# A change to a kernel

A Trainium2 kernel in raw Bass. Each change is traced through the code before it is run; then its result is given, and at the end why.

## The inputs

From the reference program:

~~~python
D_MODEL = 1024
BATCH = 1
SEQ = 1024
DEPTH = 2
DEC_BATCH = 8
DEC_SEQ = 8
PAST_LEN = 4096
PAGE_SIZE = 128
N_META = 16
W_A = D_MODEL // 4
W_B = D_MODEL // 4
W_C = D_MODEL // 2
D_MIX = W_A + W_B + W_C
H_A = 4
BW_A = W_A // H_A
CONV_W = 4
LRU_C = 8.0
HD_B = 64
H_B = W_B // HD_B
LORA_W = 32
LORA_A = 32
GN_EPS = 64e-5
H_C = 8
V_DIM = W_C // H_C
NOPE_DIM = 64
ROPE_DIM = 32
Q_RANK = D_MODEL // 4
KV_RANK = D_MODEL // 4
ROPE_THETA = 10000.0
Q_BLOCK = 128
ATTN_SCALE = (NOPE_DIM + ROPE_DIM) ** -0.5
DN_ALPHA = (2 * DEPTH) ** 0.25
DN_BETA = (8 * DEPTH) ** -0.25
_SEG = (W_A, W_A, W_B, W_B, Q_RANK, KV_RANK, ROPE_DIM, W_C)
D_IN = sum(_SEG)
SPLIT_IDX = tuple(int(i) for i in np.cumsum(_SEG)[:-1])
F32 = jnp.float32
NEG_INF = -1e30
kernel_name = 'hymba_rglru_rwkv7_mla_step'
~~~

The reference program's inputs, by name, type and shape:

~~~text
x_prompt: float32 [1, 1024, 1024]
x_sample: float32 [8, 8, 1024]
cache_ckv: float32 [2, 320, 128, 256]
cache_krope: float32 [2, 320, 128, 32]
state_conv: float32 [2, 8, 3, 256]
state_lru: float32 [2, 8, 256]
state_shift: float32 [2, 8, 256]
state_wkv: float32 [2, 8, 4, 64, 64]
page_table: int32 [8, 32]
meta_tokens: float32 [16, 1024]
w_in: float32 [2, 1024, 2080]
conv_w: float32 [2, 4, 256]
conv_b: float32 [2, 256]
lru_wr: float32 [2, 4, 64, 64]
lru_br: float32 [2, 256]
lru_wi: float32 [2, 4, 64, 64]
lru_bi: float32 [2, 256]
lru_lambda: float32 [2, 256]
rk_mix: float32 [2, 5, 256]
rk_wr: float32 [2, 256, 256]
rk_wk: float32 [2, 256, 256]
rk_wv: float32 [2, 256, 256]
rk_w0: float32 [2, 256]
rk_w1: float32 [2, 256, 32]
rk_w2: float32 [2, 32, 256]
rk_a0: float32 [2, 256]
rk_a1: float32 [2, 256, 32]
rk_a2: float32 [2, 32, 256]
rk_kk: float32 [2, 256]
rk_ka: float32 [2, 256]
rk_rk: float32 [2, 4, 64]
rk_gn_g: float32 [2, 256]
rk_gn_b: float32 [2, 256]
q_norm: float32 [2, 256]
kv_norm: float32 [2, 256]
w_uq: float32 [2, 256, 768]
w_uk: float32 [2, 256, 8, 64]
w_uv: float32 [2, 256, 8, 64]
w_out: float32 [2, 1024, 1024]
ln_g: float32 [2, 1024]
ln_b: float32 [2, 1024]
~~~

## The kernel

This version passes the check below. Parts that the changes do not touch are left out, as marked.

~~~python
from contextlib import ExitStack
import numpy as np
import concourse.bass as bass
from concourse import mybir
F32 = mybir.dt.float32
I32 = mybir.dt.int32
U32 = mybir.dt.uint32
ALU = mybir.AluOpType
ACT = mybir.ActivationFunctionType
AX = mybir.AxisListType.X
P = 128
DEPTH = 2
D = 1024
DK = D // P
N_META, SEQ = 16, 1024
TP = N_META + SEQ
NB, TS = 8, 8
NS = NB * TS
T = TP + NS
NG = 3
G = T // NG
GP = TP - 2 * G
WA = 256
CW = 4
LRU_C = 8.0
H_B, HD = 4, 64
LORA = 32
GN_EPS = 64e-5
H_C, NOPE, ROPE, VD = 8, 64, 32, 64
R = 256
PAGE, N_PAGES, N_POOL = 128, 32, 320
PAST = PAGE * N_PAGES
SCALE = (NOPE + ROPE) ** -0.5
ALPHA = (2 * DEPTH) ** 0.25
NEG = -1e30
Z_TILES = ["ua0", "ua1", "kr", "ckv0", "ckv1", "cq0", "cq1", "ub0", "ub1",
           "g0", "g1", "g2", "g3", "g4", "g5", "g6", "g7"]
Z_W = [64 if z == "kr" else P for z in Z_TILES]
Z_AT = [sum(Z_W[:i]) for i in range(len(Z_W))]
Z_COLS = sum(Z_W)
Z_LOADS = [0, 1, 3, 7, 12, 17]
N_ZL = len(Z_LOADS) - 1
CH = 32
RT_P = -(-TP // P)
RT = RT_P + NB * CH // P
RROWS = RT * P
RS0 = RT_P * P
PF = {}
for _n, _w in (("conv_w", 2 * CW), ("conv_b", 2), ("br", 2), ("bi", 2), ("lam", 2), ("mix", 10),
               ("qn", 2), ("kvn", 2)):
    PF[_n] = sum(w for _, w in PF.values()), _w
NPF = sum(w for _, w in PF.values())
PR = ["w0", "a0", "kk", "ka", "rk", "gn_g", "gn_b"]
C_ID, C_MX, C_ME, C_MS, C_MI, C_B32, C_ONE, C_GT, C_CAUS = range(9)
C_SQ = 9 * P
C_ROPE = C_SQ
# ... lines 57 to 63 stand in the diff
    i = np.arange(P)[:, None]
    j = np.arange(P)[None, :]
    s, d = i % CH, np.arange(CH)[None, :]
    sq = [i == j,
          np.concatenate([(s < d) & (s // 16 == d // 16), s <= d, s < d, s <= d], axis=1),
          np.concatenate([s // 16 < d // 16, s == d, 0 * (s + d), 0 * (s + d)], axis=1),
          (i < j) & (i // 32 == j // 32),
          (i <= j) & (i // 32 == j // 32),
          i // 32 == j // 32,
          i >= 0 * j,
          (i > j) & (i // 32 == j // 32)]
    for n, m in enumerate(sq):
        c[:, n * P:(n + 1) * P] = m
    c[:, C_CAUS * P:C_SQ] = np.where(j <= i, 0.0, NEG)
    half = ROPE // 2
    inv = np.power(np.float32(10000.0), np.float32(-2.0) * np.arange(half, dtype=np.float32) / np.float32(ROPE))
    pos = np.concatenate([np.arange(TP), np.tile(PAST + np.arange(TS), NB)]).astype(np.float32)
    ang = (pos[None, :] * inv.astype(np.float32)[:, None]).astype(np.float32).astype(np.float64)
    cos, sin = np.cos(ang), np.sin(ang)
    c[64:96, C_ROPE:C_ROPE + T] = np.concatenate([cos, cos])
    c[96:128, C_ROPE:C_ROPE + T] = np.concatenate([-sin, sin])
    row = np.arange(RROWS)
    held = (row < TP) | ((row >= RS0) & ((row - RS0) % CH < TS))
# ... lines 87 to 92 stand in the diff
    return c
WORK = 31800
def carve(work, *shapes):
    at, out = 0, []
    for shape in shapes:
        n = int(np.prod(shape))
        v = work[:, at:at + n]
        at += n
        if len(shape) == 2:
            v = v.rearrange("p (a b) -> p a b", a=shape[0])
        elif len(shape) == 3:
            v = v.rearrange("p (a b c) -> p a b c", a=shape[0], b=shape[1])
        elif len(shape) == 4:
            v = v.rearrange("p (a b c d) -> p a b c d", a=shape[0], b=shape[1], c=shape[2])
        out.append(v)
    assert at <= WORK, at
    return out
# ... lines 110 to 114 left out
def decoder(nc, consts, xT, x_tok, w_z, lru_w, pf, prow, lnrow, sconv, slru, sshift,
# ... lines 116 to 118 left out
    with ctx:
# ... lines 120 to 122 left out
        m.sconv, m.slru, m.sshift, m.swkv, m.rk_w, m.rk_w1, m.rk_w2, m.wuq = \
            sconv, slru, sshift, swkv, rk_w, rk_w1, rk_w2, wuq
        m.wuk, m.wukT, m.wuv, m.w_out, m.cache_ckv, m.cache_kr, m.pages_at = \
# ... lines 126 to 128 left out
        def sb(name, shape, dt=F32):
            return ctx.enter_context(nc.sbuf_tensor(name, shape, dt))
        m.layer_sems = []
        def sem(name, per_layer=True):
            s = ctx.enter_context(nc.semaphore(name))
            if per_layer:
                m.layer_sems.append(s.num)
            return s
        m.sem = sem
        m.psum = ctx.enter_context(nc.psum_tensor("psum", [P, 8, 512], F32))
        m.bank = [m.psum[:, i, :] for i in range(8)]
        m.const = sb("const_sb", [P, C_N])
        m.mixed = sb("mixed", [P, DK, T])
        m.ub = sb("ub", [P, 2, 1 + RROWS])
        m.cq = sb("cq", [P, 2, T])
        m.ckv = sb("ckv", [P, 2, T])
        m.kr = sb("kr", [P, T])
        m.qlat = sb("qlat", [P, 2, NB, NS])
        m.qr = sb("qr", [ROPE, NB, NS])
        m.pfs = sb("pfs", [P, NPF])
        m.work = sb("work", [P, WORK])
# ... lines 150 to 157 left out
        with nc.Block() as block:
            @block.sync
            def _(sp):
                sp.dma_start(m.const[:, :], m.consts).then_inc(s_const, 16)
# ... lines 162 to 174 left out
        with nc.Fori(0, DEPTH) as layer:
# ... lines 176 to 178 left out
            lo, hi = min(m.layer_sems), max(m.layer_sems)
            assert sorted(m.layer_sems) == list(range(lo, hi + 1))
            nc.sync.sem_clear(range(lo, hi + 1))
# ... lines 182 to 186 left out
def project_block(nc, m):
    sem, layer, const = m.sem, m.layer, m.const
# ... lines 189 to 209 left out
    CX = CW - 1
# ... lines 211 to 215 left out
    mixed, ub, ckv, cq, kr = m.mixed, m.ub, m.ckv, m.cq, m.kr
# ... lines 217 to 223 left out
    def span(g):
        return slice(g * G, (g + 1) * G)
    def smp(x):
        return x[:, TP:T].rearrange("p (s t) -> p s t", s=NB)
    with nc.Block() as block:
        @block.sync
        def _(sp):
            for i in range(N_ZL):
                a, b = Z_LOADS[i], Z_LOADS[i + 1]
                lo, hi = Z_AT[a], Z_AT[b - 1] + Z_W[b - 1]
# ... lines 234 to 382 left out
            def link(ins):
                chain[0] += 1
                ins.then_inc(s_dve, 1)
                dve.wait_ge(s_dve, chain[0])
# ... lines 387 to 469 left out
    for _s in SOLVE:
        RWKV_ORDER += [(_n, _t + _d, _k) for _n, _d, _k in [(_s, 0, 0)] + BESIDE[_s] if 0 <= _t + _d < RT]
def rwkv_block(nc, m):
    sem, layer, const = m.sem, m.layer, m.const
# ... lines 474 to 486 left out
    s_p = sem("s_p2")
# ... lines 488 to 528 left out
    ident = const[:, 0:P]
    LOGD = 0.5 * float(np.exp(-0.5))
# ... lines 531 to 562 left out
    with nc.Block() as block:
# ... lines 564 to 577 left out
            def norm(t, _):
                pool.wait_ge(s_var, t + 1)
                nc.gpsimd.tensor_tensor(mv[:, :, 3], mv[:, :, 2], half, ALU.pow).then_inc(s_gr, 1)
# ... lines 581 to 808 left out
            def take(name, after, to, done):
                def stage(t, _):
                    act.wait_ge(s_pe[name], after(t))
                    nc.scalar.copy(flat(to), bank[5][:, 0:P]).then_inc(done, 1)
                return stage
# ... lines 814 to 848 left out
        def _(dve):
            bank = m.bank
            chain, mark = [0], [0]
            def link(ins):
                chain[0] += 1
                ins.then_inc(s_dve, 1)
                dve.wait_ge(s_dve, chain[0])
# ... lines 856 to 899 left out
            def keys_decay(t, _):
                dve.wait_ge(s_p, t + 1)
# ... lines 902 to 912 left out
            def bonus_(t, _):
# ... lines 914 to 917 left out
                nc.vector.tensor_reduce(sc4, heads(rk), AX, ALU.add).then_inc(s_bon, 1)
            def prod(t, _):
# ... lines 920 to 922 left out
                both = m.psum[:, 2:4, 0:2 * P].rearrange("p b (f n) -> p b f n", f=2)
# ... lines 924 to 928 left out
                nc.vector.tensor_tensor(net.rearrange("p (b f) n -> p b f n", b=2), both[:, :, :, 0:CH],
                                        mask_e.rearrange("p (a o n) -> p a o n", a=1, o=1)
                                        .to_broadcast([P, 2, 2, CH]), ALU.mult).then_inc(s_x, 1)
                noted()
                nc.vector.transpose(flat(nd), X[:, t % 2, :, 0:CH]).then_inc(s_x, 1)
                nc.vector.tensor_tensor(z[:, 0], X[:, t % 2, :, 0:CH], four(ident_c), ALU.add).then_inc(s_x, 1)
            def turned(to, src, done):
                nc.vector.transpose(flat(to), flat(src)).then_inc(done, 1)
            def add(zi, name, k):
                dve.wait_ge(s_pe[name], k)
                src = bank[6][:, 0:P].rearrange("p (g n) -> p g n", g=H_B)
                nc.vector.tensor_tensor(z[:, zi + 1], z[:, zi], src, ALU.add).then_inc(s_z, 1)
# ... lines 941 to 958 left out
            def read(t, c):
# ... lines 960 to 962 left out
                nc.vector.tensor_tensor(
                    u[r].rearrange("p f (b j) -> p b f j", b=2),
                    m.psum[r, 0:2, 0:P].rearrange("p b (f j) -> p b f j", f=2),
                    wu[r, t % 2, :, P:2 * P].rearrange("p f (b j) -> p b f j", b=2), ALU.add).then_inc(s_u, 1)
# ... lines 967 to 974 left out
            def norm(t, _):
                dve.wait_ge(s_ob, t + 1)
                for h in range(H_B):
                    last = nc.vector.bn_stats(stats[:, h, :], ob[:, h * HD:(h + 1) * HD])
                link(last)
                for h in range(H_B):
                    last = nc.vector.bn_aggr(mv[:, h, 0:2], stats[:, h, :])
                link(last)
                nc.vector.tensor_scalar(mv[:, :, 2], mv[:, :, 1], GN_EPS, None, ALU.add).then_inc(s_var, 1)
# ... lines 984 to 987 left out
            def finish(t, _):
                dve.wait_ge(s_xh, t + 1)
                if t >= 1:
                    dve.wait_ge(s_of, t)
                link(nc.vector.tensor_tensor(on, xh, prm(5), ALU.mult))
                dve.wait_ge(s_bv, t + 1)
                nc.vector.tensor_tensor(on, on, bv[:, t % 3], ALU.add).then_inc(s_on, 1)
            def gate(t, _):
                dve.wait_ge(s_of, t + 1)
                for k in range(2):
                    src = bank[7][:, k * P:(k + 1) * P]
                    if t < RT_P:
                        n = min(P, TP - t * P)
                        y_ = m.mixed[:, 2 + k, t * P:t * P + n]
                        src = src[:, 0:n]
                    else:
                        lo = TP + (t - RT_P) * C4 * TS
                        y_ = m.mixed[:, 2 + k, lo:lo + C4 * TS].rearrange("p (s t) -> p s t", t=TS)
                        src = src.rearrange("p (s t) -> p s t", t=CH)[:, :, 0:TS]
# ... lines 1007 to 1012 left out
            dve.wait_ge(s_ld, N_LD)
            for j, i in enumerate((1, 4)):
                for k in range(2):
                    s = slice(j * LORA, (j + 1) * LORA)
                    nc.vector.tensor_scalar(wl[:, 0, k, s], w1[:, k, s], rest[:, 2 * i + k:2 * i + k + 1], None, ALU.mult)
                    last = nc.vector.tensor_scalar(wl[:, 1, k, s], w1[:, k, s], gain(i, k), None, ALU.mult)
            last.then_inc(s_fold, 1)
            dve.wait_ge(s_gnt, 1)
            nc.vector.tensor_copy(gnb, bank[4][:, 0:2 * P:P])
            run({"mix": mix, "decay": decay, "keys_norm": keys_norm, "unit": unit, "keys_decay": keys_decay,
# ... lines 1023 to 1193 stand in the diff
                        sp.dma_start(m.qrep[k][CH * a:CH * (a + 1), c // 2, (c % 2) * H_C * NS:(c % 2 + 1) * H_C * NS],
                                     m.qlat[CH * c:CH * (c + 1), k].rearrange("p b n -> p (b n)")).then_inc(m.s_qrep, 16)
            sp.wait_ge(s_qr, H_C)
            for a in range(P // CH):
                sp.dma_start(m.qrr[CH * a:CH * (a + 1)],
# ... lines 1199 to 1205 stand in the diff
                for k in range(2):
# ... lines 1207 to 1263 stand in the diff
            def link(ins):
# ... lines 1265 to 1299 stand in the diff
RING = 5
TURNS = []
for _n in range(1, UNITS + 1):
    TURNS += [("turn", _n - 1, 0), ("turn", _n - 1, 1)]
    if _n >= 5 and (_n - 5) % NW == 0:
        TURNS += [("final", (_n - 5) // NW, 0), ("final", (_n - 5) // NW, 1)]
TURNS += [("final", NU - 1, 0), ("final", NU - 1, 1)]
TURN_AT = {_j: _i for _i, _j in enumerate(TURNS)}
SW = P // CH
def sample_block(nc, m):
    sem, layer, const = m.sem, m.layer, m.const
# ... lines 1311 to 1322 left out
    s_max = sem("s_smax")
# ... lines 1324 to 1333 left out
    (pgc, pgr, kt, ktr, pr, krl, negm, alpha, lsum, lrun, mx, linv) = carve(
        m.work, (RING, 2, KEYS * R), (RING, 2, KEYS * ROPE), (2, 2, KEYS, P), (2, KEYS, CH), (KEYS * P,),
        (NS,), (NU + UNITS,), (UNITS,), (UNITS,), (NU,), (UNITS,), (NU,))
    O = m.cq[:, 0, 0:NU * R].rearrange("p (u r) -> p u r", u=NU)
    olat = m.cq[:, 1, 0:2 * H_C * NS].rearrange("p (k h n) -> p k h n", k=2, h=H_C)
    pT = m.ckv[:, :, 0:KEYS * P].rearrange("p i (j n) -> p i j n", j=KEYS)
    wuv = m.kr[:, 0:2 * H_C * VD].rearrange("p (k n) -> p k n", k=2)
# ... lines 1341 to 1345 left out
    ident = const[:, 0:P]
    qlat = m.qlat[:, :, :, :].rearrange("p k b n -> p k (b n)")
    qr = m.qr[:, :, :].rearrange("p b n -> p (b n)")
    ckv, kr = m.ckv, m.kr
    def tokens(u):
        return slice(TP + 2 * TS * u, TP + 2 * TS * (u + 1))
    def before(n):
        return negm[:, n // NW:n // NW + 1] if n % NW == 0 else negm[:, NU + n - 1:NU + n]
    with nc.Block() as block:
        @block.sync
        def _(sp):
            sp.dma_start(wuv, m.wuv[layer]).then_inc(s_wv, 16)
        @block.gpsimd
        def _(pool):
            for n in range(UNITS):
# ... lines 1361 to 1364 left out
                for s in range(2):
                    col = (2 * (n // NW) + s) * NW + n % NW
                    at = bass.IndirectOffsetOnAxis(m.pages[:, col:col + 1], 0)
                    pool.indirect_dma_start(pgc[:, n % RING, s, :], None, m.cache_ckv, at).then_inc(s_pg[n % RING], 16)
                    pool.indirect_dma_start(pgr[:, n % RING, s, :], None, m.cache_kr, at).then_inc(s_pg[n % RING], 16)
# ... lines 1370 to 1374 left out
        def _(pe):
# ... lines 1376 to 1398 left out
            def scores(n):
                for half in range(2):
                    pe.wait_ge(s_kt[half], n + 1)
                    if half == 0:
                        if n >= 1:
                            pe.wait_ge(s_e, n)
                        for a in range(SW):
                            for s in range(2):
                                r, b = slice(CH * a, CH * (a + 1)), 2 * (n // NW) + s
                                nc.tensor.matmul(m.bank[a][64 * s:64 * s + 64, 0:KEYS * CH],
                                                 qrr[r, b * NS:(b + 1) * NS], ktr[r, s].rearrange("p j n -> p (j n)"),
                                                 start=True, stop=False)
                    for c in range(SW):
                        for a in range(SW):
                            for s in range(2):
                                r, b = slice(CH * a, CH * (a + 1)), 2 * (n // NW) + s
                                last = nc.tensor.matmul(m.bank[a][64 * s:64 * s + 64, 0:KEYS * CH],
                                                        m.qrep[half][r, c // 2, (c % 2) * H_C * NS + b * NS:(c % 2) * H_C * NS + (b + 1) * NS], kt[r, half, s, :, CH * c:CH * (c + 1)],
                                                        start=False, stop=half == 1 and c == SW - 1)
                    last.then_inc(s_sc[half], 1)
            def turn(n):
                pe.wait_ge(s_e, n + 1)
                for h in range(2):
                    at = TURN_AT["turn", n, h]
                    if at >= 2:
                        pe.wait_ge(s_tne, at - 1)
                    for j in range(4):
                        last = nc.tensor.transpose(m.bank[4 + h][:, j * P:(j + 1) * P],
                                                   pr[:, (4 * h + j) * P:(4 * h + j + 1) * P], ident)
                    last.then_inc(s_tn, 1)
            def final(u):
                pe.wait_ge(s_on, u + 1)
                for k in range(2):
                    pe.wait_ge(s_tne, TURN_AT["final", u, k] - 1)
                    nc.tensor.transpose(m.bank[4 + k][:, 0:P], O[:, u, k * P:(k + 1) * P], ident).then_inc(s_tn, 1)
            def weigh(n):
                if n >= 2:
                    pe.wait_ge(s_up, n - 1)
                for j in range(KEYS):
                    if j % 4 == 0:
                        pe.wait_ge(s_tne, TURN_AT["turn", n, j // 4] + 1)
                    for s in range(2):
                        last = nc.tensor.matmul(m.bank[6 + n % 2][64 * s:64 * s + 64, 0:R],
                                                pT[:, n % 2, j, 64 * s:64 * s + 64],
                                                pgc[:, n % RING, s, j * R:(j + 1) * R], start=j == 0, stop=j == KEYS - 1)
                last.then_inc(s_pv, 1)
# ... lines 1445 to 1466 left out
        def _(act):
# ... lines 1468 to 1472 left out
            for u in range(NU):
                nc.scalar.activation(pown[:, u, :], pown[:, u, :], ACT.Exp, bias=negm[:, u:u + 1], scale=SCALE,
                                     accum_out=lrun[:, u:u + 1]).then_inc(s_owne, 1)
# ... lines 1476 to 1514 left out
            def link(ins):
                chain[0] += 1
                ins.then_inc(s_dve, 1)
                dve.wait_ge(s_dve, chain[0])
# ... lines 1519 to 1532 left out
            def maxima(n):
                dve.wait_ge(s_sc[1], n + 1)
                link(nc.vector.tensor_reduce(mx[:, n:n + 1], m.psum[:, 0:SW, 0:KEYS * CH], mybir.AxisListType.XY, ALU.max))
                nc.vector.scalar_tensor_tensor(negm[:, NU + n:NU + n + 1], mx[:, n:n + 1], -SCALE, before(n),
                                               ALU.mult, ALU.min).then_inc(s_max, 1)
# ... lines 1538 to 1576 left out
TOK_TILES = [(t * P, min(P, T - t * P)) for t in range(-(-T // P))]
def output_block(nc, m):
    sem, layer, const = m.sem, m.layer, m.const
# ... lines 1580 to 1596 left out
    ident = const[:, 0:P]
    n_t = len(TOK_TILES)
    def store(sp, t):
        lo, n = TOK_TILES[t]
# ... lines 1601 to 1663 left out
            def link(ins):
                chain[0] += 1
                ins.then_inc(s_dve, 1)
                dve.wait_ge(s_dve, chain[0])
# ... lines 1668 to 1707 left out
    ua, ga, ub, gb, cq, ckv, kr, gc = [_np.arange(a, b) for a, b in zip(seg[:-1], seg[1:])]
# ... lines 1709 to 1720 left out
        parts = [x["conv_w"][i].reshape(CW, 2, P).transpose(2, 0, 1).reshape(P, -1)]
# ... lines 1722 to 1724 left out
        return _np.concatenate(parts, axis=1)
# ... lines 1726 to 1766 left out
    ckv = r["o_ckv"].transpose(0, 3, 2, 1).reshape(L, T, R)
# ... lines 1768 to 1778 left out
~~~

## The check

Each version is built for the chip and then run in the instruction-level simulator with its race detector on. The run must end, and the outputs must be finite and agree with the reference within bounds. A version can fail by a data race, a semaphore race, a deadlock, NaN or inf, wrong values, a read of memory that it has not written, or a refusal by the build. The simulator fills memory that was never written with NaN and refuses most reads of bytes that still belong to an earlier tile.

## Change 1, to the kernel above

~~~diff
--- before.py
+++ after.py
@@ -57,7 +57,8 @@
 C_ROW = C_ROPE + T
 C_NEW = C_ROW + RT
 C_EPS = C_NEW + 2 * TS
-C_N = C_EPS + 4
+C_M8 = C_EPS + 4
+C_N = C_M8 + TP % P
 KEYS = 8
 def constants():
     c = np.zeros((P, C_N), np.float32)
@@ -87,6 +88,8 @@
     c[:, C_ROW:C_ROW + RT] = held.reshape(RT, P).T
     k = np.arange(2 * TS)[None, :]
     c[:, C_NEW:C_NEW + 2 * TS] = np.where((k // TS == i // 64) & (k % TS <= i % TS), 0.0, NEG)
+    j = np.arange(TP % P)[None, :]
+    c[:, C_M8:C_N] = np.where(j <= i % (TP % P), 0.0, NEG)
     c[:, C_EPS] = 1e-6
     c[:, C_EPS + 1] = -0.5
     c[:, C_EPS + 2] = np.arange(P) % (PAGE // KEYS)
@@ -1023,171 +1026,96 @@
                  "bonus": bonus_, "prod": prod, "n2": squares, "z1": z1, "z2": z2, "z3": z3, "zf": zf, "read": read,
                  "write": write, "norm": norm, "centre": centre, "finish": finish, "gate": gate})
 Q_TILES = [(t * P, min(P, TP - t * P)) for t in range(RT_P)]
+N_FULL = TP // P
+LAST = TP - N_FULL * P
 PAIRS = H_C // 2
+T_ORDER = [7, 0, 6, 1, 5, 2, 4, 3]
+STEPS = [(p, t) for p in range(PAIRS - 1) for t in T_ORDER] + [(PAIRS - 1, N_FULL)] + \
+        [(PAIRS - 1, t) for t in T_ORDER]
+N_STEP = len(STEPS)
+FIRST = [N_FULL * p + (p == PAIRS - 1) for p in range(PAIRS)] + [N_STEP]
+UNITS_P = [1 if t == N_FULL else 2 for _, t in STEPS]
+CHUNKS = [[(0, c) for c in range(N_FULL + 1)] if t == N_FULL else [(h, c) for h in range(2) for c in range(t + 1)]
+          for _, t in STEPS]
+GROUPS = [[c[a:a + 4] for a in range(0, len(c), 4)] for c in CHUNKS]
+START = [("q", 0, 0), ("q", 0, 1), ("q", 0, 2), ("k", 0, 0), ("k", 0, 1), ("k", 0, 2), ("lat", 0, 0),
+         ("q", 1, 0), ("q", 1, 1), ("q", 1, 2), ("lat", 1, 0)]
+START_BANK = [0, 1, 2, 3, 4, 5, 3, 0, 1, 2, 4]
+PIECES = []
+for _p in range(PAIRS):
+    _h, _s = 2 * (_p + 1), FIRST[_p]
+    if _p + 1 < PAIRS:
+        PIECES += [(_s, 0, "q", _h, 0), (_s, 1, "q", _h, 1), (_s + 1, 0, "q", _h, 2), (_s + 1, 1, "lat", _h, 0),
+                   (_s + 3, 1, "q", _h + 1, 0), (_s + 4, 0, "q", _h + 1, 1), (_s + 4, 1, "q", _h + 1, 2),
+                   (_s + 5, 0, "lat", _h + 1, 0), (_s + 5, 1, "k", _p + 1, 0), (_s + 6, 0, "k", _p + 1, 1),
+                   (_s + 6, 1, "k", _p + 1, 2)]
+    if _p >= 1:
+        PIECES += [(_s + 2, 0, "rt", _p - 1, 0), (_s + 2, 1, "norm", _p - 1, 0), (_s + 3, 0, "norm", _p - 1, 1)]
+PIECES += [(FIRST[PAIRS - 1] + 3, 1, "turn8", 0, 0), (N_STEP, 1, "rt", PAIRS - 1, 0),
+           (N_STEP + 1, 0, "norm", PAIRS - 1, 0), (N_STEP + 1, 1, "norm", PAIRS - 1, 1)]
+PIECES.sort(key=lambda x: (x[0], x[1]))
+JOBS = START + [x[2:] for x in PIECES]
+JOB_AT = {x[0:2]: len(START) + j for j, x in enumerate(PIECES)}
+ON_ACT = [sum(1 for x in JOBS[:j] if x[0] in ("q", "k", "lat", "rt")) for j in range(len(JOBS) + 1)]
+ON_DVE = [sum(1 for x in JOBS[:j] if x[0] in ("q", "norm", "turn8")) for j in range(len(JOBS) + 1)]
 def prompt_block(nc, m):
     sem, layer, const = m.sem, m.layer, m.const
+    s_wq = sem("s_wq")
+    s_wk = sem("s_wk")
+    s_wt = sem("s_wt")
     s_wuv = sem("s_wuv")
-    s_wt = sem("s_wt")
     s_v = sem("s_v")
     s_ve = sem("s_ve")
-    s_k = sem("s_k")
-    s_ke = sem("s_ke")
-    s_q = sem("s_q")
-    s_qe = sem("s_qe")
-    s_qd = sem("s_qd")
     s_krc = sem("s_krc")
-    s_ql = sem("s_ql")
+    s_j = sem("s_j")
+    s_ja = sem("s_ja")
+    s_jd = sem("s_jd")
     s_qr = sem("s_qr")
     m.s_qrep = sem("s_qrep")
-    s_qle = sem("s_qle")
     s_s = sem("s_s")
-    s_mask = sem("s_mask")
     s_max = sem("s_max")
     s_p = sem("s_p")
     s_pt = sem("s_pt")
     s_pte = sem("s_pte")
     s_o = sem("s_o")
     s_oe = sem("s_oe")
-    s_yt = sem("s_yt")
-    s_yte = sem("s_yte")
+    s_r = sem("s_r")
     s_dve = sem("s_dve3")
-    wuq, wuk, wuv, wukT, val, kt, qt, pr, pT, o_sb, mx, sm, rt, rsum = carve(
-        m.work, (2, H_C, P), (2, H_C * NOPE), (2, H_C * VD), (H_C, R), (RT_P, H_C * VD), (2, T), (2, T),
-        (2, 9 * P), (2, 9 * P), (RT_P, H_C * VD), (2,), (4,), (NG, G), (3, 4))
+    wuq, wuk, wuv, wukT, val, kt, qt, pr, pT, rope_t, q8, q8r, mx, sm, rsum, rinv, rs8 = carve(
+        m.work, (2, H_C, P), (2, H_C * NOPE), (2, H_C * VD), (H_C, R), (RT_P, H_C * VD), (2, 2, T), (2, 2, T),
+        (2, 2 * N_FULL * P), (2, 2 * N_FULL * P), (G,), (2, H_C * LAST), (H_C * LAST,), (4,), (1,), (2, 2 * N_FULL),
+        (2, 2 * N_FULL), (2,))
+    o8 = wuv[:, 0, :]
+    rT = wuv[0:2 * N_FULL, 1, 0:P]
+    sel = m.kr[0:2 * N_FULL, 0:N_FULL * P].rearrange("p (t n) -> p t n", t=N_FULL)
     ident = const[:, 0:P]
+    mask8 = const[:, C_M8:C_M8 + LAST]
     ckv, cq, kr = m.ckv, m.cq, m.kr
-    def score_bank(i, b):
-        return m.bank[2 * (i % 2) + b] if b < 2 else m.bank[6 + i % 2]
-    q_bank, k_bank = m.bank[0:3], m.bank[3:6]
-    n_q = len(Q_TILES)
     def span(g):
         return slice(g * G, (g + 1) * G)
-    def keys(t):
-        lo, n = Q_TILES[t]
-        return lo + n
-    def parts(t):
-        return [(a, min(512, keys(t) - a)) for a in range(0, keys(t), 512)]
-    def n_groups(t):
-        return -(-(t + 1) // 4)
-    per_head = sum(n_groups(t) for t in range(n_q))
-    def group_at(h, t):
-        return h * per_head + sum(n_groups(u) for u in range(t))
-    def project(pe, h):
-        if h >= 1:
-            pe.wait_ge(s_p, n_q * h)
-            pe.wait_ge(s_pte, per_head * h)
-            pe.wait_ge(s_oe, n_q * h - 1)
-        if h == 0:
-            pe.wait_ge(s_wt, 64)
-        if h % 2 == 0:
-            for n in range(NG):
-                for k in range(2):
-                    last = nc.tensor.matmul(k_bank[n][:, 0:G], wuk[:, k, h * NOPE:(h + 2) * NOPE],
-                                            ckv[:, k, span(n)], start=k == 0, stop=k == 1)
-            last.then_inc(s_k, 1)
-        for n in range(NG):
-            for k in range(2):
-                last = nc.tensor.matmul(q_bank[n][:, 0:G], wuq[:, k, h, :], cq[:, k, span(n)],
-                                        start=k == 0, stop=k == 1)
-        last.then_inc(s_q, 1)
-        pe.wait_ge(s_qe, h + 1)
-        for k in range(2):
-            last = nc.tensor.matmul(m.bank[6 + n_q * h % 2][:, k * NS:(k + 1) * NS], wukT[0:NOPE, h, k * P:(k + 1) * P],
-                                    qt[0:NOPE, h % 2, TP:T], start=True, stop=True)
-        last.then_inc(s_ql, 1)
-    def scores(pe, h, t):
-        i = n_q * h + t
-        lo, n = Q_TILES[t]
-        if t == 0:
-            pe.wait_ge(s_qd, h + 1)
-            pe.wait_ge(s_ke, h // 2 + 1)
-            pe.wait_ge(s_krc, min(h + 1, 2))
-        if t == 0:
-            pe.wait_ge(s_qle, h + 1)
-        if i >= 2:
-            pe.wait_ge(s_p, i - 1)
-            if len(parts(t)) > 2:
-                pe.wait_ge(s_oe, i - 1)
-        for b, (a, w) in enumerate(parts(t)):
-            last = nc.tensor.matmul(score_bank(i, b)[0:n, 0:w], qt[0:96, h % 2, lo:lo + n],
-                                    kt[0:96, h % 2, a:a + w], start=True, stop=True)
-        last.then_inc(s_s, 1)
-    def turn(pe, h, t):
-        i = n_q * h + t
-        lo, n = Q_TILES[t]
-        pe.wait_ge(s_p, i + 1)
-        at = group_at(h, t)
-        for g in range(n_groups(t)):
-            if at + g >= 2:
-                pe.wait_ge(s_pte, at + g - 1)
-            for c in range(4 * g, min(4 * g + 4, t + 1)):
-                w = Q_TILES[c][1]
-                last = nc.tensor.transpose(m.bank[4 + (at + g) % 2][0:w, (c % 4) * P:(c % 4) * P + n],
-                                           pr[0:n, i % 2, c * P:c * P + w], ident[0:n, 0:n])
-            last.then_inc(s_pt, 1)
-    def weigh(pe, h, t):
-        i = n_q * h + t
-        lo, n = Q_TILES[t]
-        at = group_at(h, t)
-        if i >= 2:
-            pe.wait_ge(s_oe, i - 1)
-        out = m.bank[6 + i % 2][0:n, 0:VD]
-        for c in range(t + 1):
-            pe.wait_ge(s_pte, at + c // 4 + 1)
-            w = Q_TILES[c][1]
-            last = nc.tensor.matmul(out, pT[0:w, i % 2, c * P:c * P + n], val[0:w, c, h * VD:(h + 1) * VD],
-                                    start=c == 0, stop=c == t)
-        last.then_inc(s_o, 1)
-    def maxima(dve, link, h, t):
-        i = n_q * h + t
-        lo, n = Q_TILES[t]
-        dve.wait_ge(s_s, i + 1)
-        diag = score_bank(i, lo // 512)[0:n, lo % 512:lo % 512 + n]
-        link(nc.vector.tensor_tensor(diag, diag, const[0:n, C_CAUS * P:C_CAUS * P + n], ALU.add))
-        if i >= 2:
-            dve.wait_ge(s_p, i - 1)
-        for b, (a, w) in enumerate(parts(t)):
-            last = nc.vector.tensor_reduce(sm[0:n, b:b + 1], score_bank(i, b)[0:n, 0:w], AX, ALU.max)
-        link(last)
-        if t >= 4:
-            link(nc.vector.tensor_reduce(sm[0:n, 0:1], sm[0:n, 0:len(parts(t))], AX, ALU.max))
-        nc.vector.tensor_scalar(mx[0:n, i % 2:i % 2 + 1], sm[0:n, 0:1], -SCALE, None, ALU.mult).then_inc(s_max, 1)
-    def take(dve, h, t):
-        i = n_q * h + t
-        lo, n = Q_TILES[t]
-        for g in range(n_groups(t)):
-            at = group_at(h, t) + g
-            dve.wait_ge(s_pt, at + 1)
-            if i >= 2 and g == 0:
-                dve.wait_ge(s_o, i - 1)
-            c = min(4, t + 1 - 4 * g)
-            w = P if 4 * g + c < n_q else Q_TILES[n_q - 1][1]
-            dst = pT[:, i % 2, 4 * g * P:(4 * g + c) * P].rearrange("p (c n) -> p c n", c=c)
-            src = m.bank[4 + at % 2][:, 0:c * P].rearrange("p (c n) -> p c n", c=c)
-            nc.vector.tensor_copy(dst[0:w, :, 0:n], src[0:w, :, 0:n]).then_inc(s_pte, 1)
-    def finish(dve, link, h, t):
-        i = n_q * h + t
-        lo, n = Q_TILES[t]
-        k = len(parts(t))
-        if k > 1:
-            link(nc.vector.tensor_reduce(sm[0:n, 3:4], rsum[0:n, i % 3, 0:k], AX, ALU.add))
-            src = sm[0:n, 3:4]
-        else:
-            src = rsum[0:n, i % 3, 0:1]
-        link(nc.vector.reciprocal(rsum[0:n, i % 3, 3:4], src))
-        dve.wait_ge(s_o, i + 1)
-        nc.vector.tensor_scalar(o_sb[0:n, t, h * VD:(h + 1) * VD], m.bank[6 + i % 2][0:n, 0:VD],
-                                rsum[0:n, i % 3, 3:4], None, ALU.mult).then_inc(s_oe, 1)
+    def units_to(i):
+        return sum(UNITS_P[:i])
+    def groups_to(i):
+        return sum(len(g) for g in GROUPS[:i])
+    def keys(i):
+        return TP if STEPS[i][1] == N_FULL else (STEPS[i][1] + 1) * P
+    def bank_of(j):
+        return m.bank[START_BANK[j] if j < len(START) else 7]
+    def scores_of(i, u):
+        return m.psum[:, 2 * u:2 * u + 3, :].rearrange("p b n -> p (b n)")[:, 0:keys(i)]
+    def parts(i):
+        return [(a // 512, a, min(512, keys(i) - a)) for a in range(0, keys(i), 512)]
+    def slots():
+        return range(N_STEP + 2)
     with nc.Block() as block:
         @block.sync
         def _(sp):
             for k in range(2):
-                sp.dma_start(wuv[:, k, :], m.wuv[layer, :, k, :]).then_inc(s_wuv, 16)
-            sp.dma_start(wuk, m.wuk[layer]).then_inc(s_wt, 16)
-            for k in range(2):
-                sp.dma_start(wuq[:, k], m.wuq[layer, :, k].rearrange("p (h n) -> p h n", h=H_C)).then_inc(s_wt, 16)
+                sp.dma_start(wuq[:, k], m.wuq[layer, :, k].rearrange("p (h n) -> p h n", h=H_C)).then_inc(s_wq, 16)
+            sp.dma_start(wuk, m.wuk[layer]).then_inc(s_wk, 16)
+            sp.dma_start(wuv, m.wuv[layer]).then_inc(s_wuv, 16)
             sp.dma_start(wukT[0:NOPE], m.wukT[layer]).then_inc(s_wt, 16)
-            sp.wait_ge(s_qle, H_C)
+            sp.wait_ge(s_ja, ON_ACT[JOBS.index(("lat", H_C - 1, 0)) + 1])
             for a in range(P // CH):
                 for c in range(P // CH):
                     for k in range(2):
@@ -1199,7 +1127,107 @@
                              m.qr[:, :, :].rearrange("p b n -> p (b n)")).then_inc(m.s_qrep, 16)
         @block.tensor
         def _(pe):
-            pe.wait_ge(s_wuv, 32)
+            def free(j):
+                if j < len(START):
+                    same = [i for i in range(j) if START_BANK[i] == START_BANK[j]]
+                    done = same[-1] + 1 if same else 0
+                else:
+                    done = j
+                if ON_ACT[done]:
+                    pe.wait_ge(s_ja, ON_ACT[done])
+                if ON_DVE[done]:
+                    pe.wait_ge(s_jd, ON_DVE[done])
+            def q_part(j, h, g):
+                free(j)
+                for k in range(2):
+                    last = nc.tensor.matmul(bank_of(j)[:, 0:G], wuq[:, k, h, :], cq[:, k, span(g)],
+                                            start=k == 0, stop=k == 1)
+                last.then_inc(s_j, 1)
+            def k_part(j, p, g):
+                free(j)
+                for k in range(2):
+                    last = nc.tensor.matmul(bank_of(j)[:, 0:G], wuk[:, k, 2 * p * NOPE:2 * (p + 1) * NOPE],
+                                            ckv[:, k, span(g)], start=k == 0, stop=k == 1)
+                last.then_inc(s_j, 1)
+            def lat(j, h, _):
+                free(j)
+                pe.wait_ge(s_ja, ON_ACT[JOBS.index(("q", h, 2)) + 1])
+                n = NS + LAST
+                for k in range(2):
+                    last = nc.tensor.matmul(bank_of(j)[:, k * n:(k + 1) * n], wukT[0:NOPE, h, k * P:(k + 1) * P],
+                                            qt[0:NOPE, h // 2 % 2, h % 2, TP - LAST:T], start=True, stop=True)
+                last.then_inc(s_j, 1)
+            def sums_turned(j, p, _):
+                free(j)
+                pe.wait_ge(s_r, p + 1)
+                nc.tensor.transpose(bank_of(j)[0:2 * N_FULL, 0:P], rinv[:, p % 2, :], ident).then_inc(s_j, 1)
+            def norm(j, p, half):
+                free(j)
+                for t in range(4 * half, 4 * half + 4):
+                    last = nc.tensor.matmul(bank_of(j)[:, (t % 4) * P:(t % 4 + 1) * P], sel[:, t, :], rT,
+                                            start=True, stop=True)
+                last.then_inc(s_j, 1)
+            def turn8(j, a, b):
+                free(j)
+                pe.wait_ge(s_oe, FIRST[PAIRS - 1] + 1)
+                for k in range(4):
+                    last = nc.tensor.transpose(bank_of(j)[:, k * P:(k + 1) * P], o8[:, k * P:(k + 1) * P], ident)
+                last.then_inc(s_j, 1)
+            KINDS = {"q": q_part, "k": k_part, "lat": lat, "rt": sums_turned, "norm": norm, "turn8": turn8}
+            def job(j):
+                KINDS[JOBS[j][0]](j, *JOBS[j][1:])
+            def scores(i, u):
+                p, t = STEPS[i]
+                if i >= 1:
+                    before = units_to(i - 1) + u + 1 if UNITS_P[i] == UNITS_P[i - 1] else units_to(i)
+                    pe.wait_ge(s_p, before)
+                for b, a, w in parts(i):
+                    if t == N_FULL:
+                        for k in range(2):
+                            nc.tensor.matmul(m.bank[b][:, 0:w], q8[:, k, :], ckv[:, k, a:a + w],
+                                             start=k == 0, stop=False)
+                        last = nc.tensor.matmul(m.bank[b][:, 0:w], q8r[64:96], kr[64:96, a:a + w],
+                                                start=False, stop=True)
+                    else:
+                        last = nc.tensor.matmul(m.bank[2 * u + b][:, 0:w], qt[0:96, p % 2, u, t * P:(t + 1) * P],
+                                                kt[0:96, p % 2, u, a:a + w], start=True, stop=True)
+                last.then_inc(s_s, 1)
+            def turn(i, g):
+                at = groups_to(i) + g
+                pe.wait_ge(s_p, units_to(i) + GROUPS[i][g][-1][0] + 1)
+                if at >= 2:
+                    pe.wait_ge(s_pte, at - 1)
+                for n, (u, c) in enumerate(GROUPS[i][g]):
+                    w = min(P, TP - c * P)
+                    last = nc.tensor.transpose(m.bank[4 + at % 2][0:w, n * P:(n + 1) * P],
+                                               pr[:, i % 2, u * N_FULL * P + c * P:u * N_FULL * P + c * P + w], ident)
+                last.then_inc(s_pt, 1)
+            def weigh(i, lo, hi):
+                p, t = STEPS[i]
+                if lo == 0 and i >= 1:
+                    pe.wait_ge(s_oe, i)
+                for c in range(lo, hi):
+                    if t == N_FULL:
+                        w = min(P, TP - c * P)
+                        pe.wait_ge(s_pte, groups_to(i) + c // 4 + 1)
+                        last = nc.tensor.matmul(m.bank[6], pT[0:w, i % 2, c * P:(c + 1) * P], val[0:w, c, :],
+                                                start=c == 0, stop=c == t)
+                    else:
+                        pe.wait_ge(s_pte, groups_to(i) + (t + 1 + c) // 4 + 1)
+                        for u in range(2):
+                            n = u * (t + 1) + c
+                            last = nc.tensor.matmul(m.bank[6][u * VD:(u + 1) * VD, 0:P],
+                                                    val[:, c, (2 * p + u) * VD:(2 * p + u + 1) * VD],
+                                                    pT[:, i % 2, n * P:(n + 1) * P], start=c == 0, stop=c == t)
+                if hi == t + 1:
+                    last.then_inc(s_o, 1)
+            pe.wait_ge(s_wq, 32)
+            for j in range(3):
+                job(j)
+            pe.wait_ge(s_wk, 16)
+            for j in range(3, 6):
+                job(j)
+            pe.wait_ge(s_wuv, 16)
             for t, (lo, n) in enumerate(Q_TILES):
                 if t >= 2:
                     pe.wait_ge(s_ve, t - 1)
@@ -1207,57 +1235,103 @@
                     last = nc.tensor.matmul(m.bank[6 + t % 2][0:n, :], ckv[:, k, lo:lo + n], wuv[:, k, :],
                                             start=k == 0, stop=k == 1)
                 last.then_inc(s_v, 1)
-            pe.wait_ge(s_ve, n_q)
-            for h in range(H_C):
-                project(pe, h)
-                scores(pe, h, 0)
-                for t in range(n_q):
-                    if t + 2 < n_q:
-                        scores(pe, h, t + 1)
-                    if t >= 1:
-                        weigh(pe, h, t - 1)
-                    if t + 2 == n_q:
-                        scores(pe, h, t + 1)
-                    turn(pe, h, t)
-                weigh(pe, h, n_q - 1)
-            for t, (lo, n) in enumerate(Q_TILES):
-                pe.wait_ge(s_oe, n_q * (H_C - 1) + t + 1)
-                if t >= 2:
-                    pe.wait_ge(s_yte, t - 1)
-                for k in range(4):
-                    last = nc.tensor.transpose(m.bank[t % 2][:, k * P:k * P + n],
-                                               o_sb[0:n, t, k * P:k * P + P], ident[0:n, 0:n])
-                last.then_inc(s_yt, 1)
+                if t == 1:
+                    pe.wait_ge(s_wt, 16)
+                    for j in range(6, 10):
+                        job(j)
+                if t == 6:
+                    job(10)
+            pe.wait_ge(s_krc, 1)
+            pe.wait_ge(s_ve, len(Q_TILES))
+            for i in slots():
+                if i < N_STEP:
+                    p = STEPS[i][0]
+                    if i == FIRST[p]:
+                        ready = max(j for j, x in enumerate(JOBS) if x[0] in ("q", "k", "lat") and
+                                    x[1] // (1 if x[0] == "k" else 2) == p) + 1
+                        pe.wait_ge(s_ja, ON_ACT[ready])
+                        pe.wait_ge(s_jd, ON_DVE[ready])
+                    for u in range(UNITS_P[i]):
+                        scores(i, u)
+                if (i, 0) in JOB_AT:
+                    job(JOB_AT[i, 0])
+                n_g = len(GROUPS[i - 1]) if 1 <= i <= N_STEP else 0
+                n_c = STEPS[i - 2][1] + 1 if i >= 2 else 0
+                for g in range(min(2, n_g)):
+                    turn(i - 1, g)
+                if n_c:
+                    weigh(i - 2, 0, (n_c + 1) // 2)
+                for g in range(2, min(3, n_g)):
+                    turn(i - 1, g)
+                if n_c > 1:
+                    weigh(i - 2, (n_c + 1) // 2, n_c)
+                for g in range(3, n_g):
+                    turn(i - 1, g)
+                if (i, 1) in JOB_AT:
+                    job(JOB_AT[i, 1])
         @block.scalar
         def _(act):
-            for t, (lo, n) in enumerate(Q_TILES):
+            def q_part(j, h, g):
+                nc.scalar.copy(qt[0:NOPE, h // 2 % 2, h % 2, span(g)], bank_of(j)[0:NOPE, 0:G]).then_inc(s_ja, 1)
+            def k_part(j, p, g):
+                for u in range(2):
+                    last = nc.scalar.copy(kt[0:NOPE, p % 2, u, span(g)], bank_of(j)[u * NOPE:(u + 1) * NOPE, 0:G])
+                last.then_inc(s_ja, 1)
+            def lat(j, h, _):
+                both = bank_of(j)[:, 0:2 * (NS + LAST)].rearrange("p (k n) -> p k n", k=2)
+                nc.scalar.copy(q8[:, :, h * LAST:(h + 1) * LAST], both[:, :, 0:LAST])
+                for k in range(2):
+                    last = nc.scalar.copy(m.qlat[:, k, :, h * TS:(h + 1) * TS],
+                                          both[:, k, LAST:LAST + NS].rearrange("p (b t) -> p b t", b=NB))
+                last.then_inc(s_ja, 1)
+            def sums_turned(j, p, _):
+                nc.scalar.copy(rT, bank_of(j)[0:2 * N_FULL, 0:P]).then_inc(s_ja, 1)
+            KINDS = {"q": q_part, "k": k_part, "lat": lat, "rt": sums_turned}
+            def job(j):
+                if JOBS[j][0] in KINDS:
+                    act.wait_ge(s_j, j + 1)
+                    KINDS[JOBS[j][0]](j, *JOBS[j][1:])
+            def soften(i, u):
+                p, t = STEPS[i]
+                act.wait_ge(s_max, units_to(i) + u + 1)
+                total = rs8[:, 0:1] if t == N_FULL else rsum[:, p % 2, 2 * t + u:2 * t + u + 1]
+                nc.scalar.activation(pr[:, i % 2, u * N_FULL * P:u * N_FULL * P + keys(i)], scores_of(i, u), ACT.Exp,
+                                     bias=mx[:, 2 * (i % 2) + u:2 * (i % 2) + u + 1], scale=SCALE,
+                                     accum_out=total).then_inc(s_p, 1)
+            def take(i, g):
+                at = groups_to(i) + g
+                c = GROUPS[i][g]
+                act.wait_ge(s_pt, at + 1)
+                w = min(P, TP - c[-1][1] * P)
+                nc.scalar.copy(pT[0:w, i % 2, 4 * g * P:(4 * g + len(c)) * P],
+                               m.bank[4 + at % 2][0:w, 0:len(c) * P]).then_inc(s_pte, 1)
+            def value(t):
+                n = Q_TILES[t][1]
                 act.wait_ge(s_v, t + 1)
                 nc.scalar.copy(val[0:n, t, :], m.bank[6 + t % 2][0:n, :]).then_inc(s_ve, 1)
-            for h in range(H_C):
-                if h % 2 == 0:
-                    act.wait_ge(s_k, h // 2 + 1)
-                    for j in range(2):
-                        for n in range(NG):
-                            last = nc.scalar.copy(kt[0:NOPE, j, span(n)], k_bank[n][j * NOPE:(j + 1) * NOPE, 0:G])
-                    last.then_inc(s_ke, 1)
-                act.wait_ge(s_q, h + 1)
-                for n in range(NG):
-                    last = nc.scalar.copy(qt[0:NOPE, h % 2, span(n)], q_bank[n][0:NOPE, 0:G])
-                last.then_inc(s_qe, 1)
-                act.wait_ge(s_ql, h + 1)
-                nc.scalar.copy(m.qlat[:, :, :, h * TS:(h + 1) * TS], m.bank[6 + n_q * h % 2][:, 0:2 * NS]
-                               .rearrange("p (k b t) -> p k b t", k=2, b=NB)).then_inc(s_qle, 1)
-                for t in range(n_q):
-                    i = n_q * h + t
-                    lo, n = Q_TILES[t]
-                    act.wait_ge(s_max, i + 1)
-                    if i >= 2:
-                        act.wait_ge(s_pt, group_at(h, t) - (n_groups((t - 1) % n_q)))
-                    for b, (a, w) in enumerate(parts(t)):
-                        last = nc.scalar.activation(pr[0:n, i % 2, a:a + w], score_bank(i, b)[0:n, 0:w], ACT.Exp,
-                                                    bias=mx[0:n, i % 2:i % 2 + 1], scale=SCALE,
-                                                    accum_out=rsum[0:n, i % 3, b:b + 1])
-                    last.then_inc(s_p, 1)
+            for j in range(6):
+                job(j)
+            for t in range(len(Q_TILES)):
+                value(t)
+                if t == 1:
+                    for j in range(6, 10):
+                        job(j)
+                if t == 6:
+                    job(10)
+            for i in slots():
+                n_g = len(GROUPS[i - 1]) if 1 <= i <= N_STEP else 0
+                if i < N_STEP:
+                    soften(i, 0)
+                for g in range(min(2, n_g)):
+                    take(i - 1, g)
+                if (i, 0) in JOB_AT:
+                    job(JOB_AT[i, 0])
+                if i < N_STEP and UNITS_P[i] == 2:
+                    soften(i, 1)
+                for g in range(2, n_g):
+                    take(i - 1, g)
+                if (i, 1) in JOB_AT:
+                    job(JOB_AT[i, 1])
         @block.vector
         def _(dve):
             chain = [0]
@@ -1265,35 +1339,84 @@
                 chain[0] += 1
                 ins.then_inc(s_dve, 1)
                 dve.wait_ge(s_dve, chain[0])
-            for h in range(2):
-                nc.vector.tensor_copy(kt[64:96, h, :], kr[64:96, :]).then_inc(s_krc, 1)
-            for h in range(H_C):
-                dve.wait_ge(s_q, h + 1)
-                for n in range(NG):
-                    rope = const[:, C_ROPE + n * G:C_ROPE + (n + 1) * G]
-                    nc.vector.tensor_tensor(qt[64:96, h % 2, span(n)], q_bank[n][64:96, 0:G], rope[64:96], ALU.mult)
-                    last = nc.vector.tensor_tensor(rt[64:96, n, :], q_bank[n][96:P, 0:G], rope[96:P], ALU.mult)
-                link(last)
-                nc.vector.tensor_tensor(qt[64:96, h % 2, :], qt[64:96, h % 2, :],
-                                        rt[64:96].rearrange("p n g -> p (n g)"), ALU.add).then_inc(s_qd, 1)
-                dve.wait_ge(s_qd, h + 1)
-                nc.vector.tensor_copy(m.qr[:, :, h * TS:(h + 1) * TS], qt[64:96, h % 2, TP:T]
-                                      .rearrange("p (b t) -> p b t", b=NB)).then_inc(s_qr, 1)
-                maxima(dve, link, h, 0)
-                for t in range(n_q):
-                    if t + 2 < n_q:
-                        maxima(dve, link, h, t + 1)
-                    if t >= 1:
-                        finish(dve, link, h, t - 1)
-                    if t + 2 == n_q:
-                        maxima(dve, link, h, t + 1)
-                    take(dve, h, t)
-                finish(dve, link, h, n_q - 1)
-            for t, (lo, n) in enumerate(Q_TILES):
-                dve.wait_ge(s_yt, t + 1)
-                y = m.mixed[:, 4:8, lo:lo + n]
-                nc.vector.tensor_tensor(y, y, m.bank[t % 2][:, :].rearrange("p (k n) -> p k n", k=4)[:, :, 0:n],
-                                        ALU.mult).then_inc(s_yte, 1)
+            def q_part(j, h, g):
+                n = slice(C_ROPE + g * G, C_ROPE + (g + 1) * G)
+                to = qt[64:96, h // 2 % 2, h % 2, span(g)]
+                nc.vector.tensor_tensor(to, bank_of(j)[64:96, 0:G], const[64:96, n], ALU.mult)
+                link(nc.vector.tensor_tensor(rope_t[64:96], bank_of(j)[96:P, 0:G], const[96:P, n], ALU.mult))
+                nc.vector.tensor_tensor(to, to, rope_t[64:96], ALU.add).then_inc(s_jd, 1)
+                if g == NG - 1:
+                    dve.wait_ge(s_jd, ON_DVE[j + 1])
+                    nc.vector.tensor_copy(q8r[64:96, h * LAST:(h + 1) * LAST],
+                                          qt[64:96, h // 2 % 2, h % 2, TP - LAST:TP])
+                    nc.vector.tensor_copy(m.qr[:, :, h * TS:(h + 1) * TS], qt[64:96, h // 2 % 2, h % 2, TP:T]
+                                          .rearrange("p (b t) -> p b t", b=NB)).then_inc(s_qr, 1)
+            def norm(j, p, half):
+                last = max(i for i, x in enumerate(STEPS) if x[0] == p and x[1] < N_FULL)
+                dve.wait_ge(s_oe, last + 1)
+                y = m.mixed[:, 4 + p, 4 * half * P:4 * (half + 1) * P]
+                nc.vector.tensor_tensor(y, y, bank_of(j), ALU.mult).then_inc(s_jd, 1)
+            def turn8(j, a, b):
+                for k in range(PAIRS):
+                    for u in range(2):
+                        r = slice(u * VD, (u + 1) * VD)
+                        y = m.mixed[r, 4 + k, TP - LAST:TP]
+                        at = k * P + (2 * k + u) * LAST
+                        last = nc.vector.tensor_tensor(y, y, bank_of(j)[r, at:at + LAST], ALU.mult)
+                last.then_inc(s_jd, 1)
+            KINDS = {"q": q_part, "norm": norm, "turn8": turn8}
+            def job(j):
+                if JOBS[j][0] in KINDS:
+                    dve.wait_ge(s_j, j + 1)
+                    KINDS[JOBS[j][0]](j, *JOBS[j][1:])
+            def totals(p):
+                last = max(i for i, x in enumerate(STEPS) if x[0] == p)
+                dve.wait_ge(s_p, units_to(last + 1))
+                nc.vector.reciprocal(rinv[:, p % 2, :], rsum[:, p % 2, :]).then_inc(s_r, 1)
+            def maxima(i, u):
+                t = STEPS[i][1]
+                dve.wait_ge(s_s, units_to(i) + u + 1)
+                if t == N_FULL:
+                    diag, mask = m.bank[2][:, 0:LAST], mask8
+                else:
+                    diag = m.bank[2 * u + t // 4][:, t % 4 * P:(t % 4 + 1) * P]
+                    mask = const[:, C_CAUS * P:(C_CAUS + 1) * P]
+                link(nc.vector.tensor_tensor(diag, diag, mask, ALU.add))
+                link(nc.vector.tensor_reduce(sm, scores_of(i, u), AX, ALU.max))
+                nc.vector.tensor_scalar(mx[:, 2 * (i % 2) + u:2 * (i % 2) + u + 1], sm, -SCALE, None,
+                                        ALU.mult).then_inc(s_max, 1)
+            def finish(i):
+                p, t = STEPS[i]
+                if t == N_FULL:
+                    link(nc.vector.reciprocal(rs8[:, 1:2], rs8[:, 0:1]))
+                    dve.wait_ge(s_o, i + 1)
+                    nc.vector.tensor_scalar(o8, m.bank[6], rs8[:, 1:2], None, ALU.mult).then_inc(s_oe, 1)
+                else:
+                    dve.wait_ge(s_o, i + 1)
+                    y = m.mixed[:, 4 + p, t * P:(t + 1) * P]
+                    nc.vector.tensor_tensor(y, y, m.bank[6][:, 0:P], ALU.mult).then_inc(s_oe, 1)
+            for j in range(3):
+                job(j)
+            for b in range(2):
+                for u in range(2):
+                    nc.vector.tensor_copy(kt[64:96, b, u, :], kr[64:96, :])
+            nc.vector.tensor_copy(sel.rearrange("p t (h n) -> p (t h) n", h=2),
+                                  ident[0:2 * N_FULL, 0:2 * N_FULL].rearrange("p (a o) -> p a o", o=1)
+                                  .to_broadcast([2 * N_FULL, 2 * N_FULL, VD])).then_inc(s_krc, 1)
+            for j in range(3, len(START)):
+                job(j)
+            for i in slots():
+                for a in range(2):
+                    if (i, a) in JOB_AT and JOBS[JOB_AT[i, a]][0] == "rt":
+                        totals(JOBS[JOB_AT[i, a]][1])
+                for u in range(UNITS_P[i] if i < N_STEP else 0):
+                    maxima(i, u)
+                if (i, 0) in JOB_AT:
+                    job(JOB_AT[i, 0])
+                if i >= 2:
+                    finish(i - 2)
+                if (i, 1) in JOB_AT:
+                    job(JOB_AT[i, 1])
 NU = 4
 NW = N_PAGES // KEYS
 UNITS = NU * NW
~~~

### Trace

1. Hunks in order.
- Constants: `C_M8` added, `C_N` grows by `TP % P` = 16 columns, and a mask fills `C_M8:C_N`.
- Tables: `STEPS`, `FIRST`, `CHUNKS`, `GROUPS`, `START`, `PIECES`, `JOBS`, `JOB_AT`, `ON_ACT`, `ON_DVE`.
- Semaphores: `s_wq`, `s_wk`, `s_j`, `s_ja`, `s_jd`, `s_r` join; `s_k`, `s_q`, `s_mask`, `s_yt` and others go.
- Carve: `kt`, `qt` become (2,2,T), `pr`, `pT` 2048 wide twice; new `rope_t`, `q8`, `q8r`, `rinv`, `rs8`; aliases `o8`, `rT` (in `wuv`) and `sel` (in `m.kr`).
- sync: weight loads and the `s_ja` wait before the qrep copies.
- tensor: jobs on START banks, then bank 7; scores on banks 0-3 (0-2 for the short tile), turns on 4-5, weigh on 6.
- scalar: copies, `soften`, and `take`, moved here from vector.
- vector: rope, `norm`, `turn8`, `totals`, `maxima`, `finish`.

2. Space. Carve: 2048+1024+1024+2048+4608+4416+4416+4096+4096+368+256+128+4+1+32+32+2 = 28599, under 31800. Printed SBUF tensors: 2303+8832+2818+2208+2208+1104+1024+512+30+31800 = 52839 words = 211356 bytes, against about 212,800 usable (about 208 KiB by the Trainium skill's SBUF page). That leaves about 1,450 bytes for tensors whose allocation is left out; this change adds 64 bytes. If `m.qrep` lay inside `m.work`, would it meet the longer carve? `sample_block` carves 28812 words and reads qrep while they are live, so it would have to start at or beyond 28812, above 28599. Closed as far as the printed lines allow.

3. Tables by hand. T_ORDER has 8 entries: steps 0-7 are pair 0, 8-15 pair 1, 16-23 pair 2, 24 is (3, 8), 25-32 pair 3. `N_STEP` = 33 and `FIRST` = [0, 8, 16, 25, 33]. `slots()` is 0..34. Units: 2 each, except step 24 with 1, so `units_to(24)` = 48, `units_to(25)` = 49, `units_to(33)` = 65. `PIECES` keys: pair 0 uses (0,0) to (1,1) and (3,1) to (6,1); pair 1 adds (10,0), (10,1), (11,0); pair 2 adds (18,0), (18,1), (19,0); then (27,0), (27,1), (28,0), (28,1), (33,1), (34,0), (34,1). No key repeats.

4. Prologue. Does a START bank get overwritten early? Job 6 (bank 3) waits for job 3's copy: `s_ja` 4 and `s_jd` 3. Jobs 7-9 wait for jobs 0-2, job 10 for job 4. PE order is jobs 0-5, values 0-1, jobs 6-9, values 2-6, job 10, values 7-8, and ACT walks the same order. `value` at t=2 needs `s_ve` 1, which ACT gives before its job 6. Vector runs jobs 0-2, the `kt` and `sel` copies with `s_krc`, then 7-9. All of it advances. Scalar reads rows 0-63 while vector reads 64-127 of one bank: different quadrants.

5. Step 24 uses `q8` and `q8r` of heads 6 and 7, yet the `ready` wait stands only at i = 25. Is step 24 early? Head 7's last q job is (20,1) and its lat (21,0). `pe.wait_ge(s_p, before)` with before = 48 is met by `soften(23,1)`, which ACT issues after that lat and after `s_max` 48, which vector gives after the `q8r` copy. ScalarE and VectorE queues are strict FIFO by the PSUM page. The chain closes it.

6. Ring reuse. `soften(i)` writes `pr[:, i % 2]`, last read by `turn(i-2)` in PE slot i-1, before `scores(i)`. `take(i, 0)` writes `pT[:, i % 2]` after `turn(i, 0)` in PE slot i+1, behind `weigh(i-2)` of slot i. `weigh` in bank 6 waits `s_oe` ≥ i. Its two open groups sit on partitions 0-63 and 64-127, separate quadrants, so neither start flag clears the other. Step 24 writes banks 0-2 only after all 48 units are softened, and step 25 waits for 49.

7. Short tile. `finish(24)` reads `rs8[:, 0:1]` before `dve.wait_ge(s_o, i + 1)`. Is ACT's write ordered? Slot 26 of vector has passed `maxima(26,0)`, needing `s_s` 52; PE sent that after `s_p` 50, later than soften(24). Ordered. `turn8` at (28,1) waits `s_oe` ≥ 26, reached by `finish(25)` in vector slot 27. Fine. The diagonal columns `k * P + (2 * k + u) * LAST` match the `q8` layout.

8. Normalisation, early and middle. `totals(0)` runs at slot 10 and waits `s_p` 16, reached at ACT slot 7; PE then waits `s_r` 1. `norm(0,0)` at (10,1) waits `s_oe` ≥ 8; `finish(7)` ran in slot 9. Pair 1 at (18,1) waits 16, `finish(15)` ran in slot 17. Pair 2 at (27,1) waits 24, `finish(23)` ran in slot 25. `rT` is rewritten only after PE passed the older norm matmuls. All close.

9. Normalisation, last pair. `rt` 3 is at (33,1); `totals(3)` waits `s_p` 65, given in ACT slot 32. PE does the transpose, ACT copies `rT`, and PE slot 34 runs `job(JOB_AT[34, 0])` and then `weigh(32, ...)`. On vector, slot 34 has no maxima and meets first:
`if (i, 0) in JOB_AT: job(JOB_AT[i, 0])`, and only afterwards `if i >= 2: finish(i - 2)`.
Job (34,0) is `norm(3, 0)`. Inside, `last = max(i ... if x[0] == p and x[1] < N_FULL)` = 32, then `dve.wait_ge(s_oe, last + 1)` demands 33.

10. Can `s_oe` be 33 there? Only `finish` increments it, once per call in either branch. Vector slots 2..33 have run `finish(0)`..`finish(31)`: 32 increments. The 33rd comes from `finish(32)`, which stands after the waiting job on the same vector stream. Vector waits at 32 for an increment only its own later instruction makes. PE can finish `weigh(32)`, but `s_o` 33 does not release a wait on `s_oe`. PE's second norm at (34,1) then waits `free(j)` on `s_jd`, which also never comes.

11. Could that order be avoided? Piece (34,0) comes from `(N_STEP + 1, 0, "norm", PAIRS - 1, 0)` and the sort keeps the slot. The earlier pairs pass because their norm lies at least two slots after the final step's `finish`; only the tail puts norm ahead of finish in one slot. The values are build-time constants, so this holds on every schedule.

12. Remaining places. sync waits `s_ja` for lat 7 (slot 21) and `s_qr` 8, both reached. `sel` takes rows 0-15 of `m.kr`, while the keys used are on 64-95; `sample_block` overwrites columns 0-1023 of every row anyway. Reuse of `rope_t` by the next q part is a write after an in-order read on one vector queue; whether the detector objects is not shown.

13. Weighing: the one fault found is certain. Vector should stop in slot 34 of the first layer at `s_oe` ≥ 33 with the count at 32. No certain earlier fault appeared. The forecast is a hang.

Verdict before the run: it deadlocks (chance of passing: 3 in 100).

### Result

The version failed with a data race.

~~~text
RaceCondition: Single-core race (core 0)
WRITE(work) without proper synchronization with prior op READ(work) which is DVE instruction #738, but this WRITE is only synchronized with DVE instructions through #737.
Prior Instruction I-8866 : DVE TensorTensor wait:S[s_dve3]>=1 out=[dt.float32@work_set+2050368:[[31800, 32], [1, 368]]] in=[dt.float32@work_set+2050368:[[31800, 32], [1, 368]], dt.float32@work_set+2062976:[[31800, 32], [1, 368]]] op=AluOpType.add  update:S[s_jd]++1
Current Instruction I-8869 : DVE TensorTensor out=[dt.float32@work_set+2062976:[[31800, 32], [1, 368]]] in=[dt.float32@psum_set+393728:[[4096, 32], [1, 368]], dt.float32@const_sb_set+222608:[[2303, 32], [1, 368]]] op=AluOpType.mult  update:S[s_dve3]++1
~~~

## Trying a fix

The message names a write after a read of `rope_t`. I-8866 is the `ALU.add` of `q_part`, DVE instruction #738, which reads `rope_t`; I-8869 is the next `q_part`'s multiply by `const[96:P, n]`, which writes the same 368 words while synchronized only through #737. #737 is the multiply that `link` awaits. The add raises `s_jd`, but `q_part` awaits it only under `if g == NG - 1`. The change shrank the scratch from `(NG, G)` to one `(G,)`, so parts 0 and 1 lack that order; step 12 left this open. Every part must await its add, which one moved wait supplies. Steps 9 to 11 also hold: `norm(3, 0)` in slot 34 awaits `s_oe` 33 before `finish(32)`, so the vector stream must finish first.

~~~diff
--- before.py
+++ after.py
@@ -1346,6 +1346,6 @@
                 link(nc.vector.tensor_tensor(rope_t[64:96], bank_of(j)[96:P, 0:G], const[96:P, n], ALU.mult))
                 nc.vector.tensor_tensor(to, to, rope_t[64:96], ALU.add).then_inc(s_jd, 1)
+                dve.wait_ge(s_jd, ON_DVE[j + 1])
                 if g == NG - 1:
-                    dve.wait_ge(s_jd, ON_DVE[j + 1])
                     nc.vector.tensor_copy(q8r[64:96, h * LAST:(h + 1) * LAST],
                                           qt[64:96, h // 2 % 2, h % 2, TP - LAST:TP])
@@ -1412,8 +1412,8 @@
                 for u in range(UNITS_P[i] if i < N_STEP else 0):
                     maxima(i, u)
+                if i >= 2:
+                    finish(i - 2)
                 if (i, 0) in JOB_AT:
                     job(JOB_AT[i, 0])
-                if i >= 2:
-                    finish(i - 2)
                 if (i, 1) in JOB_AT:
                     job(JOB_AT[i, 1])
~~~

`ON_DVE[j + 1]` counts the add just issued, so the wait is met and orders the next write of `rope_t`. In slot 34 `finish(32)` raises `s_oe` to 33 before both norms. In other slots `finish(i - 2)` needs `weigh(i - 2)`, which the tensor stream reaches without the vector's job of that slot, so no cycle arises. Space is unchanged. The remaining risk is a further race or wrong value behind these two faults; none was found in the printed lines. Chance of passing: 82 in 100.

The patched version passed the check.

The pass shows that the race is gone and that the run ends; neither hunk was tested alone, and the patched version was not run on a chip. The wait cures the race. "Every part must await its add" is too wide: bank-7 jobs already get that order from `free(j)`, and part 2 already waited. The swap adds more order than needed: only slot 34 requires it, and elsewhere `job(i, 0)` gives up running ahead of `finish(i - 2)`.

## Why change 1 failed

On VectorE the write must follow a completed wait or an explicit drain that covers the earlier read, even on one engine; the message reports that this order is missing. Before the change, `rt` had a slice for each span, and `dve.wait_ge(s_qd, h + 1)` stood before the next head.

In the new code PE's `free(1)` finds no earlier job on bank 1, so `s_j` 2 carries no `s_jd` increment, and `link` waits only after the overwrite. Job 2 after 1, 8 after 7 and 9 after 8 have the same gap. Bank-7 jobs do not, because `free(j)` waits for `ON_DVE[j]`.

On a chip the race is likely harmless (not run). Under the Trainium skill's held model on the VectorE page, job 1's first multiply reads PSUM from partition 64 after a PSUM read that started at 96. It is therefore held until the add has finished, and `rope_t` is written later still.

The trace in hindsight. Step 12 named the reuse of `rope_t` and left it with "whether the detector objects is not shown". Step 4 had already computed the START waits but tested them only for banks. The printed code showed the gap: those waits give no order between neighbouring jobs on different banks.

The hang of steps 9 to 11 is sound by the code, but no run showed it, since the race stopped the first jobs. The patched version removes it by putting `finish(32)` ahead of the norm in slot 34.

Step 11's "at least two slots after" is false. `norm(0,0)` at (10,1) comes one slot after `finish(7)` in slot 9, and pair 1 is alike.

To carry over. When a change makes one scratch buffer serve consecutive jobs on VectorE, check that a wait covering the previous job's last read stands before the next job's write, first in the prologue, where bank-reuse waits may not supply it.
